# A change to a kernel

A Trainium2 kernel in Tile for eight cores. Each change is traced through the code before it is run; then its result is given, and at the end why.

## The inputs

From the reference program:

~~~python
D_MODEL = 2048
BATCH = 1
SEQ = 256
DEPTH = 2
N_META = 16
GRID_W = 64
GLA_HEADS = 4
GLA_DK = 128
GLA_DV = 256
GLA_RANK = 16
GLA_TAU = 16.0
GLA_CHUNK = 64
NA_HEADS = 16
NA_DH = 64
NA_WIN_H = 8
NA_WIN_W = 16
NA_QB = 16
NA_KB = 32
D_FF = 4 * D_MODEL
DEEPNORM_ALPHA = (2 * DEPTH) ** 0.25
DEEPNORM_BETA = (8 * DEPTH) ** -0.25
LN_EPS = 1e-5
MIX_WIDTH = GLA_HEADS * GLA_DV + NA_HEADS * NA_DH
PROJ_SIZES = (GLA_HEADS * GLA_DK, GLA_HEADS * GLA_DK, GLA_HEADS * GLA_DV, GLA_HEADS * GLA_DV,
              2 * GLA_RANK, NA_HEADS * NA_DH, NA_HEADS * NA_DH, NA_HEADS * NA_DH)
kernel_name = "hybrid_gla_natten_deepnorm_encoder"
_drawn_inputs = setup_float32
def setup_float32(seed: int = 0) -> dict:
    key = jax.random.key(0)
    ks = jax.random.split(key, 14)
    nrm = jax.random.normal
    f32 = jnp.float32
    p_total = sum(PROJ_SIZES)
    return {
        "x": nrm(ks[0], (BATCH, SEQ, D_MODEL), f32),
        "meta": nrm(ks[1], (N_META, D_MODEL), f32),
        "w_in": nrm(ks[2], (DEPTH, D_MODEL, p_total), f32) * D_MODEL ** -0.5,
        "gla_w_up": nrm(ks[3], (DEPTH, 2, GLA_RANK, GLA_HEADS * GLA_DK), f32) * GLA_RANK ** -0.5,
        "gla_b_up": 0.1 * nrm(ks[4], (DEPTH, 2, GLA_HEADS * GLA_DK), f32),
        "gla_norm_w": 1.0 + 0.02 * nrm(ks[5], (DEPTH, GLA_DV), f32),
        "na_rel_bias": 0.1 * nrm(ks[6], (DEPTH, NA_HEADS, 2 * NA_WIN_H - 1, 2 * NA_WIN_W - 1), f32),
        "w_out": nrm(ks[7], (DEPTH, MIX_WIDTH, D_MODEL), f32) * (MIX_WIDTH ** -0.5 * DEEPNORM_BETA),
        "ln1_w": 1.0 + 0.02 * nrm(ks[8], (DEPTH, D_MODEL), f32),
        "ln1_b": 0.02 * nrm(ks[9], (DEPTH, D_MODEL), f32),
        "w_ff1": nrm(ks[10], (DEPTH, D_MODEL, D_FF), f32) * D_MODEL ** -0.5,
        "w_ff2": nrm(ks[11], (DEPTH, D_FF, D_MODEL), f32) * (D_FF ** -0.5 * DEEPNORM_BETA),
        "ln2_w": 1.0 + 0.02 * nrm(ks[12], (DEPTH, D_MODEL), f32),
        "ln2_b": 0.02 * nrm(ks[13], (DEPTH, D_MODEL), f32),
    }
def setup_float32(seed=0):
    import zlib
    import numpy as np
    out = dict(_drawn_inputs(seed))
    spreads = {}
    factors = {'gla_b_up': 6.293, 'gla_norm_w': 8.0, 'na_rel_bias': 8.0}
    for name, (base, spread) in spreads.items():
        noise = np.random.default_rng([zlib.crc32(name.encode()), seed]).standard_normal(out[name].shape)
        drawn = base * np.exp(spread * noise) if base else spread * noise
        out[name] = __import__('jax').numpy.asarray(drawn.astype(out[name].dtype))
    for name, factor in factors.items():
        out[name] = (out[name] * factor).astype(out[name].dtype)
    return out
def setup_inputs():
    return {k: jnp.asarray(v).astype(jnp.bfloat16) for k, v in setup_float32(0).items()}
~~~

## The kernel

This version passes the check below. Parts that the changes do not touch are left out, as marked.

~~~python
from concourse import mybir, bass
AX = ("core_a", "core_b", "hbm")
NC8 = 8
T = 272
TP = 274
NM = 16
D = 2048
KT = 16
DEPTH = 2
ALPHA = (2 * DEPTH) ** 0.25
EPS = 1e-5
NEG = -30000.0
# ... lines 13 to 24 left out
def mk(ap, off, dims):
    return bass.AP(ap.tensor, ap.offset + off, [list(ap.ap[0])] + [list(d) for d in dims])
def kernel(tc, ins, outs):
    nc = tc.nc
    bf = mybir.dt.bfloat16
# ... lines 30 to 32 left out
    OP = mybir.AluOpType
    AXX = mybir.AxisListType.X
    G = [list(range(NC8))]
    V, S, P, PE, SY = nc.vector, nc.scalar, nc.gpsimd, nc.tensor, nc.sync
    out = outs[0]
    with (
# ... lines 39 to 43 left out
        tc.psum_pool(name="pm", bufs=3) as pm,
        tc.psum_pool(name="pa", bufs=3) as pa,
        tc.psum_pool(name="pn", bufs=2) as pn,
        tc.tile_pool(name="dr", bufs=1, space=bass.MemoryType.DRAM) as drp,
    ):
        S.preload_act_table_set("natural_log_exp_and_others")
        gpid = nc.partition_id()
        pid = SY.partition_id()
# ... lines 52 to 59 stand in the diff
        pid2 = V.snap(vpid * 2)
        xtok = cp.tile([128, 2, 256], bf, name="xtok")
        mtok = cp.tile([16, 256], bf, name="mtok")
        SY.dma_start(out=xtok[:], in_=ins["x"][0].rearrange("(a p) d -> p a d", p=128))
        SY.dma_start(out=mtok[:], in_=ins["meta"][:, :])
        ident = cp.tile([128, 128], bf, name="ident")
        P.memset(ident[:], 1.0)
        P.affine_select(out=ident[:], in_=ident[:], pattern=[[1, 128]], compare_op=OP.is_equal, fill=0.0, base=0, channel_multiplier=-1)
        prow = cp.tile([32, 128], bf, name="prow")
        lrow = cp.tile([128, 128], bf, name="lrow")
        wup = cp.tile([32, DEPTH, 2, 128], bf, name="wup")
        V.memset(prow[:], 0.0)
        V.memset(wup[:], 0.0)
        for z in range(2):
# ... lines 74 to 82 stand in the diff
            inc = cc.remote_dma_broadcast_einops(dst, src, remote_sem=cc.sems[i], **{kind: pattern})
            cc.wait_inc(cc.sems[i], inc, acquire=[dst])
        hT = ap.tile([128, KT, TP], bf, name="hT")
# ... lines 86 to 104 stand in the diff
                tc.add_manual_dep(dma.ins, inst.ins.name, mybir.DependencyInfo(mybir.DependencyClass.Sync, mybir.DependencyReason.DATA), reason="pace")
        def chunks_win(l, slot_tag, halves):
            wt = wp.tile([128, KT, NCOL], bf, name=f"win{l}", tag=slot_tag)
            wsrc = ins["w_in"][l].rearrange("(kt p) c -> p kt c", p=128)
            col = {"lr": 3072, "A": colA, "B": colB, "C": colC, "D": colD}
            win[l] = wt
            todo = []
            for n, (o, w) in SEG.items():
                c = col[n]
                nh = 1 if n == "lr" else halves
                st = KT // nh
                for h in range(nh):
                    ks = slice(h * st, h * st + st)
                    src = wsrc[:, ks, c:c + w] if isinstance(c, int) else wsrc[:, ks, bass.ds(c, w)]
                    todo.append((wt[:, ks, o:o + w], src))
            return todo
        def chunks_wout(l):
            wt = wp.tile([128, KT, 256], bf, name=f"wout{l}", tag=f"wout{l}")
            wout[l] = wt
            src = ins["w_out"][l].rearrange("(kt p) c -> p kt c", p=128)
            return [(wt[:, k:k + 8, :], src[:, k:k + 8, :]) for k in range(0, KT, 8)]
        def chunks_ff1(l, tag):
            wt = wp.tile([128, KT, 1024], bf, name=f"ff1{l}", tag=tag)
            wff1[l] = wt
            src = ins["w_ff1"][l].rearrange("(kt p) c -> p kt c", p=128)
            return [(wt[:, k:k + 8, c:c + 256], src[:, k:k + 8, c:c + 256]) for c in range(0, 1024, 256) for k in (0, 8)]
        def chunks_ff2(l, tag):
            wt = wp.tile([128, 8, 2048], bf, name=f"ff2{l}", tag=tag)
            wff2[l] = wt
            src = ins["w_ff2"][l].rearrange("(kt p) c -> p kt c", p=128)
            return [(wt[:, k:k + 1, :], src[:, k:k + 1, :]) for k in range(8)]
        def pump(todo, n, inst=None):
            for _ in range(min(n, len(todo))):
                o, i = todo.pop(0)
                d = SY.dma_start(out=o, in_=i)
                gate(d, inst)
        win = [None, None]
        wout = [None, None]
        wff1 = [None, None]
        wff2 = [None, None]
        q_win0 = chunks_win(0, "s1", 2)
        bts = [None, None]
        def bias_load(l):
            bt = cp.tile([128, 4, 6, 64], bf, name=f"bt{l}", tag="bt")
            bts[l] = bt
            base = ins["na_rel_bias"][:, :, :, :]
            todo = []
            for half in range(2):
                src = bass.AP(base.tensor, base.offset + l * 1860 + (5 - half) * 31 - 48, [[1, 64], [465, 4], [31, 6], [1, 64]])
                for h in range(4):
# ... lines 155 to 163 stand in the diff
        V.memset(lnc[:], 1.0 / D)
        lnm = cp.tile([8, 128], f32, name="lnm")
        V.memset(lnm[:], -1.0 / D)
        epsc = cp.tile([128, 1], f32, name="epsc")
        V.memset(epsc[:], EPS)
        msm = cp.tile([128, 128], bf, name="msm")
        V.memset(msm[:], 1.0 / 256)
        flip = cp.tile([128, 128], bf, name="flip")
# ... lines 172 to 184 left out
        for half in range(2):
            pr = slice(64 * half, 64 * half + 64)
# ... lines 187 to 195 left out
        td = cp.tile([128, 4, 128], bf, name="td")
# ... lines 197 to 199 left out
        C = cp.tile([128, 2 * (T + 1)], f32, name="C")
        V.memset(C[:], 0.0)
        ga = cp.tile([128, 5, 2, 17], f32, name="ga")
        V.memset(ga[:], 0.0)
        onesT = cp.tile([128, 1], f32, name="onesT")
        V.memset(onesT[:], 1.0)
        def lncol(which, l, j):
            return pown[:, 2 * which + l, j:j + 1]
        pp = pa.tile([128, 32], bf, name="pp", tag="pa")
# ... lines 209 to 220 stand in the diff
        pump(q_out0, 99)
        q_ff10 = chunks_ff1(0, "s2")
        pump(q_ff10, 99)
        st_rx = ap.tile([8, 2, T], f32, name="st_rx")
        def layernorm(cc, z, which, l, lo):
            n = T - lo
            zb = t1.tile([128, 2, T], bf, name="zb", tag="zb")
            sq = t1.tile([128, 2, T], bf, name="sq", tag="sq")
            V.tensor_copy(zb[:, :, lo:], z[:, :, lo:])
            S.activation(out=sq[:, :, lo:], in_=z[:, :, lo:], func=ACT.Square)
            st = ap.tile([1, 2, T], f32, name="st", tag="lg")
            for i, src in enumerate((zb, sq)):
                ps = pa.tile([128, 512], f32, name="ps_st", tag="pa")
# ... lines 234 to 240 stand in the diff
            PE.matmul(e2[:, 0:n], lhsT=lnc[:], rhs=st_rx[:, 1, lo:], start=True, stop=True)
            msq = t1.tile([128, T], f32, name="msq", tag="rm")
            rstd = t1.tile([128, T], f32, name="rstd", tag="rstd")
            S.activation(out=msq[:, 0:n], in_=mu[:, 0:n], func=ACT.Square)
            V.scalar_tensor_tensor(out=rstd[:, 0:n], in0=e2[:, 0:n], scalar=EPS, in1=msq[:, 0:n], op0=OP.add, op1=OP.subtract)
            V.tensor_scalar(out=rstd[:, 0:n], in0=rstd[:, 0:n], scalar1=EPS, scalar2=None, op0=OP.max)
            S.activation(out=rstd[:, 0:n], in_=rstd[:, 0:n], func=ACT.Ln)
            S.activation(out=rstd[:, 0:n], in_=rstd[:, 0:n], func=ACT.Exp, scale=-0.5)
# ... lines 249 to 260 left out
        def ln_send(cc, i, z, j, which, l, lo):
            n = T - lo
            zw = tp.tile([128, T], bf, name="zw")
            S.activation(out=zw[:, 0:n], in_=z[:, j, lo:], func=ACT.Copy, scale=lncol(2 * which, l, j))
            send(cc, i, mk(hT[:], j * TP + lo, [[2 * TP, 8], [1, n]]), zw[:, 0:n])
            if j == 0:
                stt["zb"] = t1.tile([128, 2, T], bf, name="zb", tag="zb")
                stt["sq"] = t1.tile([128, 2, T], bf, name="sq", tag="sq")
            V.tensor_copy(stt["zb"][:, j, lo:], z[:, j, lo:])
            S.activation(out=stt["sq"][:, j, lo:], in_=z[:, j, lo:], func=ACT.Square)
        stt = {}
        def ln_stats(cc, i, z, which, l, lo, rows):
            n = T - lo
            st = ap.tile([1, 2, T], f32, name="st", tag="lg")
            for si, src in enumerate((stt["zb"], stt["sq"])):
                ps = pa.tile([128, 512], f32, name="ps_st", tag="pa")
# ... lines 277 to 282 left out
            mmu = PE.matmul(mu[:, 0:n], lhsT=lnm[:], rhs=st_rx[:, 0, lo:], start=True, stop=True)
# ... lines 284 to 292 left out
            if rows:
                sd = t1.tile([2, T], f32, name="sd", tag="rm")
                mr = cp.tile([2, T], bf, name="mr")
                S.activation(out=sd[:], in_=lnv[0:2, :], func=ACT.Exp, scale=0.5)
                V.tensor_scalar(out=sd[:], in0=sd[:], scalar1=id2[:, 1:2], scalar2=None, op0=OP.mult)
                V.scalar_tensor_tensor(out=mr[:], in0=negmu[0:2, :], scalar=id2[:, 0:1], in1=sd[:], op0=OP.mult, op1=OP.add)
            for j in range(2):
                P.tensor_tensor(out=hown[:, j, lo:], in0=z[:, j, lo:], in1=negmu[:, lo:], op=OP.add)
# ... lines 301 to 306 stand in the diff
                V.tensor_copy(hT[:, :, T + i], wcol[:, c:c + 16])
        for l in range(DEPTH):
            last = l == DEPTH - 1
            lo = NM if last else 0
            nt = T - lo
            W = win[l]
            yo = ap.tile([128, 2, T], bf, name="yo")
            def proj(name):
                o, w = UNITS[name]
                ps = pm.tile([128, 512], f32, name="ps_proj", tag="pm")
                for k in range(KT):
                    PE.matmul(ps[0:w, 0:T], lhsT=W[:, k, o:o + w], rhs=hT[:, k, 0:T], start=(k == 0), stop=(l == 0 and k == KT - 1))
                if l == 1:
                    PE.matmul(ps[0:w, 0:T], lhsT=cdr[:, UN.index(name), 0:w], rhs=mr[:], start=False, stop=True)
                return ps
            def evac(dst, ps, scale=1.0, w=128):
                if l == 0:
                    S.activation(out=dst, in_=ps[0:w, 0:T], func=ACT.Copy, scale=scale)
                elif scale == 1.0:
                    V.tensor_tensor(out=dst, in0=ps[0:w, 0:T], in1=rstd_[0:w, :], op=OP.mult)
                else:
                    V.scalar_tensor_tensor(out=dst, in0=ps[0:w, 0:T], scalar=scale, in1=rstd_[0:w, :], op0=OP.mult, op1=OP.mult)
            with tc.If(gpid < 4) as cmp:
                ps_lr = proj("lr")
                lr = tp.tile([32, T], bf, name="lr")
                evac(lr[:], ps_lr, w=32)
                xg = ap.tile([128, 2, T], f32, name="xg", tag="xg")
                lg = ap.tile([128, 2, T], f32, name="lg", tag="lg")
                for z in range(2):
# ... lines 336 to 362 stand in the diff
                V.tensor_tensor(out=ga[:, 4], in0=mk(Ca, 8, [[273, 2], [16, 17]]), in1=mk(Ca, 256, [[273, 2], [0, 17]]), op=OP.subtract)
                gx = tp.tile([128, 5, 2, 17], f32, name="gx")
                S.activation(out=gx[:], in_=ga[:], func=ACT.Abs)
                gb = tp.tile([128, 5, 2, 17], bf, name="gb")
# ... lines 367 to 373 stand in the diff
                for li, SS in enumerate(LEVELS):
                    H, nb, p16 = SS // 2, 256 // SS, SS // 16
                    hb = p16 // 2
                    for z in range(2):
                        for dst, src, late in (((kt_, kd, z == 1), (qt_, qd, z == 0)) if li else ((k0, kd, z == 1), (q0, qd, z == 0))):
                            o = H if late else 0
# ... lines 380 to 412 stand in the diff
                        PE.matmul(FB[:, 2 * s + z, :], lhsT=kd[:, z, 128 * s:128 * s + 128], rhs=qd[:, z, 128 * s:128 * s + 128], start=True, stop=True)
                V.copy_predicated(td[:], mdiag[:].bitcast(u16), FB[:])
                A = [pa.tile([128, 512], f32, name=f"A{i}", tag="pa") for i in range(3)]
                for s in range(2):
                    o = 128 * s
                    for z in range(2):
                        K_, Q_ = kt_[:, 1, z], qt_[:, 1, z]
# ... lines 420 to 432 left out
                PE.matmul(A[0][:, 256:272], lhsT=kt_[:, 3, 0, 0:128], rhs=qt_[:, 3, 0, 256:272], start=True, stop=True)
                PE.matmul(A[1][:, 256:272], lhsT=kt_[:, 3, 0, 128:256], rhs=qt_[:, 3, 0, 256:272], start=True, stop=True)
                PE.matmul(A[2][0:16, 0:256], lhsT=kt_[:, 3, 1, 256:272], rhs=qt_[:, 3, 1, 0:256], start=True, stop=True)
                for z in range(2):
                    PE.matmul(A[2][0:16, 256 + 16 * z:272 + 16 * z], lhsT=kd[:, z, 256:272], rhs=qd[:, z, 256:272], start=True, stop=True)
                asb = ap.tile([128, 3, T], bf, name="asb", tag="asb")
                S.copy(asb[:, 0, :], A[0][:, 0:T])
# ... lines 440 to 450 stand in the diff
                            PE.matmul(ps_o[:, 128 * s:128 * s + 128], lhsT=gvt[:, s, jc], rhs=td[:, 2 * s + z, :], start=(s == 0 and z == 0), stop=False)
                    for z in range(2):
                        PE.matmul(ps_o[:, 256:272], lhsT=gvt[0:16, 2, jc], rhs=tt[:, z, :], start=False, stop=False)
                    PE.matmul(ps_o[:, 0:T], lhsT=gvt[:, 0, jc], rhs=asb[:, 0, :], start=False, stop=False)
                    PE.matmul(ps_o[:, 0:T], lhsT=gvt[:, 1, jc], rhs=asb[:, 1, :], start=False, stop=False)
                    PE.matmul(ps_o[:, 0:256], lhsT=gvt[0:16, 2, jc], rhs=asb[0:16, 2, 0:256], start=False, stop=True)
# ... lines 457 to 468 stand in the diff
                nk = ap.tile([128, 2, T], bf, name="nk", tag="kd")
                nq = ap.tile([128, 2, T], bf, name="nq", tag="qd")
                nvt = ap.tile([128, 3, 256], bf, name="nvt", tag="gvt")
                pem = ap.tile([16, 4, 16], bf, name="pem")
                pes = []
                def softmax(sp, dst, np_, n):
                    nmx = tp.tile([128, 1], f32, name="nmx")
                    V.tensor_reduce(out=nmx[0:np_], in_=sp[0:np_, 0:n], axis=AXX, op=OP.max, negate=True)
                    sm = tp.tile([128, 1], f32, name="sm")
                    S.activation(out=dst, in_=sp[0:np_, 0:n], func=ACT.Exp, bias=nmx[0:np_], accum_out=sm[0:np_])
                    V.reciprocal(sm[0:np_], sm[0:np_])
                    V.tensor_scalar(out=dst, in0=dst, scalar1=sm[0:np_], scalar2=None, op0=OP.mult)
# ... lines 481 to 487 stand in the diff
                        pr = slice(64 * hh, 64 * hh + 64)
                        for qt in range(2):
                            sp = pa.tile([128, 512], f32, name="sp", tag="pa")
                            PE.matmul(sp[:, 0:T], lhsT=nq[pr, j, 16 + 128 * qt:144 + 128 * qt], rhs=nk[pr, j, :], start=True, stop=False)
                            bsl = bt[:, 2 * j + hh, 2 - 2 * qt:6 - 2 * qt, :].rearrange("p a b -> p (a b)")
                            PE.matmul(sp[:, 16:T], lhsT=flip[:], rhs=bsl, start=False, stop=True)
                            softmax(sp, pe4[:, hh, qt], 128, T)
                        if not last:
# ... lines 496 to 504 stand in the diff
                    PE.transpose(pv[0:16, 2, :], nvT[:, 0:16], ident[:])
# ... lines 506 to 529 stand in the diff
                set_wb(0, l)
                z1 = ap.tile([128, 2, T], f32, name="z1", tag="z")
                for j in range(2):
                    ps = pm.tile([128, 512], f32, name="ps_mix", tag="pm")
                    for ki, k in enumerate((*range(0, 16, 2), *range(1, 16, 2))):
                        mm = PE.matmul(ps[:, 0:nt], lhsT=wout[l][:, k, 128 * j:128 * j + 128], rhs=ex[:, k, lo:], start=(ki == 0), stop=(ki == 15))
                        if l == 0 and j == 0 and ki == 0:
                            q_pre = chunks_ff2(0, "s3")
                            pump(q_pre, 2, mm)
                    V.scalar_tensor_tensor(out=z1[:, j, lo:], in0=hown[:, j, lo:], scalar=ALPHA, in1=ps[:, 0:nt], op0=OP.mult, op1=OP.add)
                    ln_send(cc, 2 + j, z1, j, 0, l, lo)
                ln_stats(cc, 4, z1, 0, l, lo, False)
            u = ap.tile([128, 8, T], bf, name="u", tag="u")
            for m in range(8):
                ps = pm.tile([128, 512], f32, name="ps_ff1", tag="pm")
                for k in range(KT):
                    mm = PE.matmul(ps[:, 0:nt + 2], lhsT=wff1[l][:, k, 128 * m:128 * m + 128], rhs=hT[:, k, lo:], start=(k == 0), stop=(k == KT - 1))
# ... lines 547 to 555 stand in the diff
                rl = tp.tile([128, T], f32, name="rl", tag="arg")
                V.scalar_tensor_tensor(out=rl[:, 0:nt], in0=negmu[:, lo:], scalar=cd[:, 0:1], in1=ps[:, 0:nt], op0=OP.mult, op1=OP.add)
                V.tensor_tensor(out=rl[:, 0:nt], in0=rl[:, 0:nt], in1=rstd_[:, lo:], op=OP.mult)
                S.activation(out=rl[:, 0:nt], in_=rl[:, 0:nt], func=ACT.Relu, bias=cd[:, 1:2])
                S.activation(out=u[:, m, lo:], in_=rl[:, 0:nt], func=ACT.Square)
# ... lines 561 to 584 stand in the diff
                    cdc = cp.tile([128, 14], bf, name="cdc")
# ... lines 586 to 592 stand in the diff
                    for ui, (o, w) in enumerate(UNITS.values()):
                        PE.transpose(pcr[:, ui, 0:w], cdc[0:w, 2 * ui:2 * ui + 2], ident[0:w, 0:w])
# ... lines 595 to 612 stand in the diff
            for g in range(0, KT, 8):
                po = pa.tile([128, 8, 128], bf, name="po", tag="pa")
                for i in range(8):
                    PE.transpose(po[:, i, :], hT[:, g + i, 16 + 128 * qt:144 + 128 * qt], ident[:])
                if g == 0:
                    V.tensor_copy(ob[:, 0:1024], po[:].rearrange("p a b -> p (a b)"))
                else:
                    S.copy(ob[:, 1024:2048], po[:].rearrange("p a b -> p (a b)"))
            SY.dma_start(out=out[0, 128 * qt:128 * qt + 128, :], in_=ob[:])
~~~

## The check

Each version is built for the chip and then run in the instruction-level simulator with its race detector on. The run must end, and the outputs must be finite and agree with the reference within bounds. A version can fail by a data race, a semaphore race, a deadlock, NaN or inf, wrong values, a read of memory that it has not written, or a refusal by the build. The simulator fills memory that was never written with NaN and refuses most reads of bytes that still belong to an earlier tile. Tile gives a tile its slot at its first write; tiles of one tag take their slots in the order in which the code first writes them, while other ready work may be reordered; a deadlock over slots is found when the kernel is built. The race detector takes semaphore waits and drains, with what follows from them, as order. Queue order serves between TensorE's matmuls and transposes, except in the row-tile case below; on another engine it does not order a compute instruction's write after an earlier compute instruction's read, whatever the distance. It also counts as data races, when nothing orders them, two engines on one PSUM bank and 32-partition quadrant, reads included; two matmuls from different row tiles of one tiling mode into one bank and quadrant; and two Pool instructions in which different Q7 cores both read or both write the same 16 partitions, the cores being counted from each operand's start partition. A wait on an engine's compute instruction covers its earlier compute instructions. Most reads of SBUF or PSUM bytes last written under another tensor's name are refused, padding included.

## Change 1, to the kernel above

~~~diff
--- before.py
+++ after.py
@@ -52,8 +52,8 @@
         grp = pid // 4
         hq = pid % 4
         hn = pid // 5 + pid // 6 + pid // 7
-        colA = SY.snap(hq * 256 + grp * 4128 + 1024)
-        colB = SY.snap(hq * 256 + grp * 1056 + 2048)
+        colA = SY.snap(hq * 256 + grp * 2080 + 1024)
+        colB = SY.snap(hq * 256 + grp * 3104 + 2048)
         colC = SY.snap(hq * 128 + hn * 128 + grp * 4128)
         colD = SY.snap(hq * 128 + hn * 128 + grp * 3744 + 512)
         vpid = V.partition_id()
@@ -74,9 +74,6 @@
             S.dma_start(out=wup[16 * z:16 * z + 16, :, z, :], in_=ins["gla_w_up"][:, z].rearrange("l r p -> r l p"))
         S.dma_start(out=prow[16:20, :], in_=ins["gla_norm_w"][:, :].rearrange("l (j p) -> (l j) p", p=128))
         S.dma_start(out=prow[20:24, :], in_=ins["gla_b_up"][:, :, :].rearrange("l z p -> (l z) p"))
-        LN = ("ln1_w", "ln1_b", "ln2_w", "ln2_b")
-        for i, n in enumerate(LN):
-            S.dma_start(out=lrow[32 * i:32 * i + 32, :], in_=ins[n][:, :].rearrange("l (f p) -> (l f) p", p=128))
         def coll(outs_, n):
             return tc.collective(replica_groups=G, shared_outs=outs_, sems=n)
         def send(cc, i, dst, src, pattern="R p f -> S p R f", kind="repeat"):
@@ -86,19 +83,20 @@
         ex = ap.tile([128, 16, T], bf, name="ex", tag="ex")
         hown = ap.tile([128, 2, T], f32, name="hown")
         h0 = t1.tile([128, 2, T], bf, name="h0", tag="zb")
-        with coll([hT[:]], 2) as cc:
+        with coll([hT[:]], 1) as cc:
             for j in range(2):
                 pt = pa.tile([128, T], bf, name="pt", tag="pa")
                 f = slice(128 * j, 128 * j + 128)
                 PE.transpose(pt[:, 16:144], xtok[:, 0, f], ident[:])
                 PE.transpose(pt[:, 144:272], xtok[:, 1, f], ident[:])
                 PE.transpose(pt[:, 0:16], mtok[:, f], ident[0:16, 0:16])
-                V.tensor_copy(h0[:, j, :], pt[:])
-                send(cc, j, mk(hT[:], j * TP, [[2 * TP, 8], [1, T]]), h0[:, j, :])
-                S.copy(hown[:, j, :], pt[:])
+                (V.tensor_copy if j else S.copy)(h0[:, j, :], pt[:])
+                (S.copy if j else V.tensor_copy)(hown[:, j, :], pt[:])
+            send(cc, 0, mk(hT[:], 0, [[2 * TP, 8], [TP, 2], [1, T]]), h0[:], "R p j f -> S p R j f")
+            trig0 = cc.triggers[-1]
         NCOL = 800
-        SEG = {"lr": (0, 32), "C": (32, 128), "D": (160, 128), "B": (288, 256), "A": (544, 256)}
-        UNITS = {"lr": (0, 32), "C": (32, 128), "D": (160, 128), "B0": (288, 128), "B1": (416, 128), "A0": (544, 128), "A1": (672, 128)}
+        SEG = {"lr": (0, 32), "C": (32, 128), "D": (160, 128), "A": (288, 256), "B": (544, 256)}
+        UNITS = {"lr": (0, 32), "C": (32, 128), "D": (160, 128), "A0": (288, 128), "A1": (416, 128), "B0": (544, 128), "B1": (672, 128)}
         UN = list(UNITS)
         def gate(dma, inst):
             if inst is not None:
@@ -155,9 +153,13 @@
                     sh = bass.AP(src.tensor, src.offset + 465 * h, [[1, 64], [31, 6], [1, 64]])
                     todo.append((bt[64 * half:64 * half + 64, h], sh))
             return todo
-        pump(q_win0, 5)
+        pump(q_win0, 1)
+        pump(q_win0, 6, trig0)
         pump(bias_load(0), 99)
         pump(q_win0, 99)
+        LN = ("ln1_w", "ln1_b", "ln2_w", "ln2_b")
+        for i, n in enumerate(LN):
+            SY.dma_start(out=lrow[32 * i:32 * i + 32, :], in_=ins[n][:, :].rearrange("l (f p) -> (l f) p", p=128))
         ones_b = cp.tile([128, 1], bf, name="ones_b")
         V.memset(ones_b[:], 1.0)
         lnc = cp.tile([8, 128], f32, name="lnc")
@@ -209,12 +211,6 @@
         PE.transpose(pp[:], prow[:], ident[0:32, 0:32])
         pcol = cp.tile([128, 32], f32, name="pcol")
         V.tensor_copy(pcol[:], pp[:])
-        pl = pa.tile([128, 128], bf, name="pl", tag="pa")
-        PE.transpose(pl[:], lrow[:], ident[:])
-        wcol = cp.tile([128, 128], bf, name="wcol")
-        V.tensor_copy(wcol[:], pl[:])
-        pown = cp.tile([128, 8, 2], f32, name="pown")
-        V.tensor_copy(pown[:], wcol[:].rearrange("p (a f) -> p a f", f=16)[:, :, bass.ds(pid2, 2)])
         id2 = cp.tile([2, 2], f32, name="id2")
         V.tensor_copy(id2[:], ident[0:2, 0:2])
         q_out0 = chunks_wout(0)
@@ -234,7 +230,7 @@
                 for j in range(2):
                     PE.matmul(ps[0:1, 0:n], lhsT=ones_b[:], rhs=src[:, j, lo:], start=(j == 0), stop=(j == 1))
                 V.tensor_copy(st[:, i, lo:], ps[0:1, 0:n])
-            send(cc, 2, st_rx[:, :, lo:], st[:, :, lo:], "R p a f -> S (R p) a f")
+            send(cc, 1, st_rx[:, :, lo:], st[:, :, lo:], "R p a f -> S (R p) a f")
             mu = pa.tile([128, 512], f32, name="mu", tag="pa")
             e2 = pa.tile([128, 512], f32, name="e2", tag="pa")
             PE.matmul(mu[:, 0:n], lhsT=lnc[:], rhs=st_rx[:, 0, lo:], start=True, stop=True)
@@ -301,6 +297,10 @@
                 P.tensor_tensor(out=hown[:, j, lo:], in0=hown[:, j, lo:], in1=rstd_[:, lo:], op=OP.mult)
                 P.tensor_scalar(out=hown[:, j, lo:], in0=hown[:, j, lo:], scalar1=lncol(2 * which, l, j), scalar2=lncol(2 * which + 1, l, j), op0=OP.mult, op1=OP.add)
             return mr, mmu
+        def warm(n, rhs):
+            for _ in range(n):
+                wps = pn.tile([128, 512], f32, name="wps", tag="pn")
+                PE.matmul(wps[:], lhsT=ident[:], rhs=rhs, start=True, stop=True)
         def set_wb(which, l):
             for i in range(2):
                 c = (2 * which + i) * 32 + 16 * l
@@ -336,27 +336,26 @@
                     psg = pa.tile([128, 512], f32, name="psg", tag="pa")
                     PE.matmul(psg[:, 0:T], lhsT=wup[:, l, z, :], rhs=lr[:], start=True, stop=True)
                     i = 20 + 2 * l + z
+                    V.tensor_scalar(out=lg[:, z, :], in0=psg[:, 0:T], scalar1=pcol[:, i:i + 1], scalar2=-80.0, op0=OP.add, op1=OP.max)
+                    S.activation(out=lg[:, z, :], in_=lg[:, z, :], func=ACT.Exp, scale=-1.0)
+                    S.activation(out=lg[:, z, :], in_=lg[:, z, :], func=ACT.Ln, bias=1.0)
                     V.tensor_scalar(out=xg[:, z, :], in0=psg[:, 0:T], scalar1=pcol[:, i:i + 1], scalar2=-159.0, op0=OP.add, op1=OP.max)
-                S.activation(out=lg[:], in_=xg[:], func=ACT.Abs)
-                S.activation(out=lg[:], in_=lg[:], func=ACT.Exp, scale=-1.0)
-                S.activation(out=lg[:], in_=lg[:], func=ACT.Ln, bias=1.0)
-                V.scalar_tensor_tensor(out=lg[:], in0=xg[:], scalar=0.0, in1=lg[:], op0=OP.min, op1=OP.subtract)
                 for z in range(2):
+                    V.scalar_tensor_tensor(out=lg[:, z, :], in0=lg[:, z, :], scalar=-1.0, in1=xg[:, z, :], op0=OP.mult, op1=OP.min)
                     V.tensor_tensor_scan(out=C[:, 273 * z + 1:273 * z + 273], data0=mk(onesT[:], 0, [[0, T]]), data1=lg[:, z, :], initial=0.0, op0=OP.mult, op1=OP.add)
                 ps_q = proj("C")
-                q2 = ap.tile([128, 2, T], bf, name="q2", tag="q2")
-                evac(q2[:, 0, :], ps_q, 128.0 ** -0.5)
-                S.copy(q2[:, 1, :], q2[:, 0, :])
+                qq = ap.tile([128, T], bf, name="qq")
+                evac(qq[:], ps_q, 128.0 ** -0.5)
                 ps_k = proj("D")
                 kk = ap.tile([128, T], bf, name="kk")
                 evac(kk[:], ps_k)
                 Ca = C[:]
                 dg = tp.tile([128, 2, T], f32, name="arg", tag="arg")
-                V.tensor_tensor(out=mk(dg[:], 0, [[T, 2], [16, 17], [1, 16]]), in0=mk(Ca, 1, [[T, 2], [16, 17], [1, 16]]), in1=mk(Ca, 8, [[273, 2], [16, 17], [0, 16]]), op=OP.subtract)
                 E = ap.tile([128, 4, T], bf, name="E")
-                S.activation(out=mk(E[:], 0, [[3 * T, 2], [1, T]]), in_=dg[:], func=ACT.Exp, scale=1.0 / 16)
-                S.activation(out=E[:, 2, :], in_=dg[:, 0, :], func=ACT.Exp, scale=-1.0 / 16)
-                S.activation(out=E[:, 1, :], in_=dg[:, 1, :], func=ACT.Exp, scale=-1.0 / 16)
+                for z in range(2):
+                    V.tensor_tensor(out=mk(dg[:], z * T, [[16, 17], [1, 16]]), in0=mk(Ca, T * z + 1, [[16, 17], [1, 16]]), in1=mk(Ca, 273 * z + 8, [[16, 17], [0, 16]]), op=OP.subtract)
+                    S.activation(out=E[:, z, :], in_=dg[:, z, :], func=ACT.Exp, scale=(1.0 - 2 * z) / 16)
+                    S.activation(out=E[:, 2 + z, :], in_=dg[:, z, :], func=ACT.Exp, scale=(2 * z - 1.0) / 16)
                 for li, SS in enumerate(LEVELS):
                     nb, p16 = 256 // SS, SS // 16
                     V.tensor_tensor(out=mk(ga[:], li * 34, [[17, 2], [p16, nb], [1, p16]]), in0=mk(Ca, 8, [[273, 2], [SS, nb], [16, p16]]), in1=mk(Ca, SS // 2, [[273, 2], [SS, nb], [0, p16]]), op=OP.subtract)
@@ -367,7 +366,7 @@
                 S.activation(out=gb[:], in_=gx[:], func=ACT.Exp, scale=-1.0 / 16)
                 qd = ap.tile([128, 2, T], bf, name="qd")
                 kd = ap.tile([128, 2, T], bf, name="kd")
-                V.tensor_tensor(out=qd[:], in0=E[:, 0:2, :], in1=q2[:], op=OP.mult)
+                V.tensor_tensor(out=qd[:], in0=E[:, 0:2, :], in1=mk(qq[:], 0, [[0, 2], [1, T]]), op=OP.mult)
                 V.tensor_tensor(out=kd[:], in0=E[:, 2:4, :], in1=mk(kk[:], 0, [[0, 2], [1, T]]), op=OP.mult)
                 kt_ = ap.tile([128, 4, 2, T], bf, name="kt_", tag="u")
                 qt_ = ap.tile([128, 4, 2, T], bf, name="qt_", tag="z")
@@ -380,33 +379,10 @@
                             dd = [[SS, nb], [16, hb], [1, 16]]
                             (V if src is kd else P).tensor_tensor(out=mk(dst[:], (2 * max(li - 1, 0) + z) * T + o, dd), in0=mk(src[:], z * T + o, dd), in1=mk(gb[:], (2 * li + z) * 17 + (hb if late else 0), [[p16, nb], [1, hb], [0, 16]]), op=OP.mult)
                 for z in range(2):
-                    for dst, src, late in ((kt_, kd, z == 1), (qt_, qd, z == 0)):
+                    for dst, src, late in ((qt_, qd, z == 0), (kt_, kd, z == 1)):
                         o, nb = (256, 1) if late else (0, 16)
                         dd = [[16, nb], [1, 16]]
-                        (V if src is kd else P).tensor_tensor(out=mk(dst[:], (6 + z) * T + o, dd), in0=mk(src[:], z * T + o, dd), in1=mk(gb[:], (8 + z) * 17 + o // 16, [[1, nb], [0, 16]]), op=OP.mult)
-                rr = ap.tile([128, 2, T], f32, name="rr")
-                rm = ap.tile([128, 2, T], f32, name="rmx")
-                sr = ap.tile([128, 2, T], f32, name="sr")
-                for j in range(2):
-                    evac(rr[:, j], proj(f"B{j}"))
-                P.tensor_scalar(out=rm[:], in0=rr[:], scalar1=-80.0, scalar2=None, op0=OP.max)
-                S.activation(out=rm[:], in_=rm[:], func=ACT.Exp, scale=-1.0)
-                S.activation(out=rm[:], in_=rm[:], func=ACT.Ln, bias=1.0)
-                S.activation(out=rm[:], in_=rm[:], func=ACT.Exp, scale=-1.0)
-                for j in range(2):
-                    c = 16 + 2 * l + j
-                    P.tensor_scalar(out=sr[:, j], in0=rr[:, j], scalar1=pcol[:, c:c + 1], scalar2=None, op0=OP.mult)
-                P.tensor_tensor(out=sr[:], in0=sr[:], in1=rm[:], op=OP.mult)
-                vT = ap.tile([128, 2, T], bf, name="vT")
-                for j in range(2):
-                    evac(vT[:, j], proj(f"A{j}"))
-                pv = pn.tile([128, 3, 256], bf, name="pv", tag="pn")
-                for j in range(2):
-                    for i, (c0, cn) in enumerate(((0, 128), (128, 128), (256, 16))):
-                        PE.transpose(pv[0:cn, i, 128 * j:128 * j + 128], vT[:, j, c0:c0 + cn], ident[:])
-                gvt = ap.tile([128, 3, 256], bf, name="gvt")
-                V.tensor_copy(gvt[:, 0:2, :], pv[:, 0:2, :])
-                S.copy(gvt[0:16, 2, :], pv[0:16, 2, :])
+                        V.tensor_tensor(out=mk(dst[:], (6 + z) * T + o, dd), in0=mk(src[:], z * T + o, dd), in1=mk(gb[:], (8 + z) * 17 + o // 16, [[1, nb], [0, 16]]), op=OP.mult)
                 FB = pn.tile([128, 4, 128], f32, name="FB", tag="pn")
                 for s in range(2):
                     for z in range(2):
@@ -440,11 +416,21 @@
                 V.tensor_copy(asb[:, 1, :], A[1][:, 0:T])
                 S.copy(asb[0:16, 2, 0:256], A[2][0:16, 0:256])
                 V.copy_predicated(tt[:], mdiag[0:16, 0:2, 0:16].bitcast(u16), A[2][0:16, 256:288].rearrange("p (a b) -> p a b", a=2))
+                vT = ap.tile([128, 2, T], bf, name="vT")
+                for j in range(2):
+                    evac(vT[:, j], proj(f"A{j}"))
+                pv = pn.tile([128, 3, 256], bf, name="pv", tag="pn")
+                for j in range(2):
+                    for i, (c0, cn) in enumerate(((0, 128), (128, 128), (256, 16))):
+                        PE.transpose(pv[0:cn, i, 128 * j:128 * j + 128], vT[:, j, c0:c0 + cn], ident[:])
+                gvt = ap.tile([128, 3, 256], bf, name="gvt")
+                V.tensor_copy(gvt[:, 0:2, :], pv[:, 0:2, :])
+                S.copy(gvt[0:16, 2, :], pv[0:16, 2, :])
                 ms = pn.tile([128, 512], f32, name="ms", tag="pn")
                 pso = []
                 for j in range(2):
                     jc = slice(128 * j, 128 * j + 128)
-                    ps_o = pm.tile([128, 512], f32, name="ps_o", tag="pm")
+                    ps_o = pa.tile([128, 512], f32, name="ps_o", tag="pa")
                     pso.append(ps_o)
                     for s in range(2):
                         for z in range(2):
@@ -457,12 +443,23 @@
                     osq = tp.tile([128, T], bf, name="osq")
                     S.activation(out=osq[:], in_=ps_o[:, 0:T], func=ACT.Square)
                     PE.matmul(ms[:, 0:T], lhsT=msm[:], rhs=osq[:], start=(j == 0), stop=(j == 1))
-                    V.tensor_tensor(out=sr[:, j], in0=ps_o[:, 0:T], in1=sr[:, j], op=OP.mult)
-                rs = t1.tile([128, T], f32, name="rs", tag="rstd")
-                S.activation(out=rs[:], in_=ms[:, 0:T], func=ACT.Ln, bias=epsc[:])
-                S.activation(out=rs[:], in_=rs[:], func=ACT.Exp, scale=-0.5)
-                for j in range(2):
-                    V.tensor_tensor(out=yo[:, j], in0=sr[:, j], in1=rs[:], op=OP.mult)
+                lr1 = ap.tile([128, 2, T], f32, name="lr1", tag="rmx")
+                sr = ap.tile([128, 2, T], f32, name="sr")
+                rr = ap.tile([128, 2, T], f32, name="rr")
+                for j in range(2):
+                    evac(rr[:, j], proj(f"B{j}"))
+                    c = 16 + 2 * l + j
+                    V.tensor_scalar(out=lr1[:, j], in0=rr[:, j], scalar1=-80.0, scalar2=None, op0=OP.max)
+                    S.activation(out=lr1[:, j], in_=lr1[:, j], func=ACT.Exp, scale=-1.0)
+                    S.activation(out=lr1[:, j], in_=lr1[:, j], func=ACT.Ln, bias=1.0)
+                    P.tensor_scalar(out=rr[:, j], in0=rr[:, j], scalar1=pcol[:, c:c + 1], scalar2=None, op0=OP.mult)
+                lms = t1.tile([128, T], f32, name="lms", tag="rstd")
+                S.activation(out=lms[:], in_=ms[:, 0:T], func=ACT.Ln, bias=epsc[:])
+                for j in range(2):
+                    V.tensor_tensor(out=sr[:, j], in0=pso[j][:, 0:T], in1=rr[:, j], op=OP.mult)
+                    V.scalar_tensor_tensor(out=lr1[:, j], in0=lms[:], scalar=0.5, in1=lr1[:, j], op0=OP.mult, op1=OP.add)
+                    S.activation(out=lr1[:, j], in_=lr1[:, j], func=ACT.Exp, scale=-1.0)
+                    V.tensor_tensor(out=yo[:, j], in0=sr[:, j], in1=lr1[:, j], op=OP.mult)
             with cmp.Else():
                 bias_mask(l)
                 bt = bts[l]
@@ -481,7 +478,7 @@
                 for j in range(2):
                     evac(nk[:, j], proj("CD"[j]))
                 for j in range(2):
-                    evac(nq[:, j], proj(f"B{j}"), 0.125)
+                    evac(nq[:, j], proj(f"A{j}"), 0.125)
                     pe4 = ap.tile([128, 2, 2, T], bf, name=f"pe{j}", tag=("rr", "rmx")[j])
                     pes.append(pe4)
                     for hh in range(2):
@@ -496,9 +493,21 @@
                             sp = pa.tile([128, 512], f32, name="spm", tag="pa")
                             PE.matmul(sp[0:16, 0:16], lhsT=nq[pr, j, 0:16], rhs=nk[pr, j, 0:16], start=True, stop=True)
                             softmax(sp, pem[:, 2 * j + hh], 16, 16)
+                pts = [ap.tile([128, 2, 3, T], bf, name=f"pts{j}", tag=("stage", "pts1")[j]) for j in range(2)]
+                def ptrans(j):
+                    for hh in range(2):
+                        pT = pn.tile([128, 3, T], bf, name="pT", tag="pn")
+                        for qt in range(2):
+                            for i, (c0, cn) in enumerate(((16, 128), (144, 128), (0, 16))):
+                                PE.transpose(pT[0:cn, i, 16 + 128 * qt:144 + 128 * qt], pes[j][:, hh, qt, c0:c0 + cn], ident[:])
+                        if not last:
+                            PE.transpose(pT[0:16, 2, 0:16], pem[:, 2 * j + hh], ident[0:16, 0:16])
+                        V.tensor_copy(pts[j][:, hh, 0:2, 16:], pT[:, 0:2, 16:])
+                        S.copy(pts[j][0:16, hh, 2, lo:], pT[0:16, 2, lo:])
                 for j in range(2):
                     nvT = tp.tile([128, T], bf, name="nvT")
-                    evac(nvT[:], proj(f"A{j}"))
+                    evac(nvT[:], proj(f"B{j}"))
+                    ptrans(j)
                     pv = pn.tile([128, 3, 128], bf, name="pvn", tag="pn")
                     PE.transpose(pv[:, 0, :], nvT[:, 16:144], ident[:])
                     PE.transpose(pv[:, 1, :], nvT[:, 144:272], ident[:])
@@ -506,24 +515,22 @@
                     vc = slice(128 * j, 128 * j + 128)
                     S.copy(nvt[:, 0:2, vc], pv[:, 0:2, :])
                     S.copy(nvt[0:16, 2, vc], pv[0:16, 2, :])
-                for j in range(2):
-                    pts = ap.tile([128, 2, 3, T], bf, name=f"pts{j}", tag=("stage", "pts1")[j])
-                    ynps = pm.tile([128, 512], f32, name="ynps", tag="pm")
+                    ynps = pa.tile([128, 512], f32, name="ynps", tag="pa")
                     for hh in range(2):
                         pr = slice(64 * hh, 64 * hh + 64)
-                        pT = pn.tile([128, 3, T], bf, name="pT", tag="pn")
-                        for qt in range(2):
-                            for i, (c0, cn) in enumerate(((16, 128), (144, 128), (0, 16))):
-                                PE.transpose(pT[0:cn, i, 16 + 128 * qt:144 + 128 * qt], pes[j][:, hh, qt, c0:c0 + cn], ident[:])
-                        if not last:
-                            PE.transpose(pT[0:16, 2, 0:16], pem[:, 2 * j + hh], ident[0:16, 0:16])
-                        V.tensor_copy(pts[:, hh, 0:2, 16:], pT[:, 0:2, 16:])
-                        S.copy(pts[0:16, hh, 2, lo:], pT[0:16, 2, lo:])
                         vr = slice(128 * j + 64 * hh, 128 * j + 64 * hh + 64)
-                        PE.matmul(ynps[pr, lo:T], lhsT=nvt[0:16, 2, vr], rhs=pts[0:16, hh, 2, lo:], start=True, stop=False)
+                        PE.matmul(ynps[pr, lo:T], lhsT=nvt[0:16, 2, vr], rhs=pts[j][0:16, hh, 2, lo:], start=True, stop=False)
                         for i in range(2):
-                            PE.matmul(ynps[pr, 16:T], lhsT=nvt[:, i, vr], rhs=pts[:, hh, i, 16:], start=False, stop=(i == 1))
+                            PE.matmul(ynps[pr, 16:T], lhsT=nvt[:, i, vr], rhs=pts[j][:, hh, i, 16:], start=False, stop=(i == 1))
                     S.copy(yo[:, j, lo:], ynps[:, lo:T])
+            if l == 0:
+                pl = pa.tile([128, 128], bf, name="pl", tag="pa")
+                PE.transpose(pl[:], lrow[:], ident[:])
+                wcol = cp.tile([128, 128], bf, name="wcol")
+                V.tensor_copy(wcol[:], pl[:])
+                pown = cp.tile([128, 8, 2], f32, name="pown")
+                V.tensor_copy(pown[:], wcol[:].rearrange("p (a f) -> p a f", f=16)[:, :, bass.ds(pid2, 2)])
+            warm(9, td[:].rearrange("p a b -> p (a b)"))
             with coll([ex[:], hT[:], st_rx[:]], 5) as cc:
                 for j in range(2):
                     send(cc, j, mk(ex[:], j * T + lo, [[2 * T, 8], [1, nt]]), yo[:, j, lo:])
@@ -547,9 +554,10 @@
                     if k == 0:
                         if l == 0:
                             if m == 0:
-                                q_pre.extend(bias_load(1))
                                 q_pre.extend(chunks_win(1, "s1", 2))
                                 q_pre.extend(chunks_wout(1))
+                            if m == 1:
+                                pump(bias_load(1), 99, mm)
                             pump(q_pre, 2 if m > 1 else 0, mm)
                 cd = tp.tile([128, 2], f32, name="cd")
                 V.tensor_copy(cd[:], ps[:, nt:nt + 2])
@@ -561,24 +569,31 @@
             with coll([ex[:], hT[:], st_rx[:]], 4 if last else 5) as cc:
                 stg = ap.tile([128, 2, 8, T], bf, name="stg", tag="stage")
                 z2 = ap.tile([128, 2, T], f32, name="z2", tag="z")
+                def sum_piece(j):
+                    ps = pm.tile([128, 512], f32, name="ps_sum", tag="pm")
+                    for r in range(8):
+                        PE.matmul(ps[:, 0:nt], lhsT=ident[:], rhs=ex[:, 8 * j + r, lo:], start=(r == 0), stop=(r == 7))
+                    V.scalar_tensor_tensor(out=z2[:, j, lo:], in0=hown[:, j, lo:], scalar=ALPHA, in1=ps[:, 0:nt], op0=OP.mult, op1=OP.add)
+                    if not last:
+                        ln_send(cc, 1 + 2 * j, z2, j, 1, l, lo)
                 for j in range(2):
                     for r in range(8):
                         ft = 2 * r + j
                         ps = pm.tile([128, 512], f32, name="ps_ff2", tag="pm")
                         for k in range(8):
-                            mm = PE.matmul(ps[:, 0:nt], lhsT=wff2[l][:, k, 128 * ft:128 * ft + 128], rhs=u[:, k, lo:], start=(k == 0), stop=(k == 7))
+                            mmf = mm = PE.matmul(ps[:, 0:nt], lhsT=wff2[l][:, k, 128 * ft:128 * ft + 128], rhs=u[:, k, lo:], start=(k == 0), stop=(k == 7))
                             if k == 0 and l == 0:
-                                if j == 0 and r < 6:
-                                    pump(q_pre, 2 if r % 2 else 1, mm)
-                                if j == 1 and r == 0:
-                                    q_pre.extend(chunks_ff1(1, "s2"))
-                                if j == 1 and 0 < r < 5:
+                                if j == 0 and r < 3:
                                     pump(q_pre, 1, mm)
+                                if j == 1 and 0 < r < 3:
+                                    pump(q_pre, 1, mm)
+                        if j == 1 and r == 5:
+                            sum_piece(0)
                         if r % 2 == 0:
                             V.tensor_copy(stg[:, j, r, lo:], ps[:, 0:nt])
                         else:
                             S.copy(stg[:, j, r, lo:], ps[:, 0:nt])
-                    send(cc, j, ex[:, 8 * j:8 * j + 8, lo:], stg[:, j, :, lo:], "R p S f -> S p R f", "rearrange")
+                    send(cc, 2 * j, ex[:, 8 * j:8 * j + 8, lo:], stg[:, j, :, lo:], "R p S f -> S p R f", "rearrange")
                 mr = None
                 if not last:
                     cdr = cp.tile([2, 7, 128], bf, name="cdr")
@@ -586,7 +601,9 @@
                     pcd = pa.tile([128, 14], f32, name="pcd", tag="pa")
                     for ui, (o, w) in enumerate(UNITS.values()):
                         for k in range(KT):
-                            PE.matmul(pcd[0:w, 2 * ui:2 * ui + 2], lhsT=win[1][:, k, o:o + w], rhs=mk(wcol[:], 64 + 16 * l + k, [[32, 2]]), start=(k == 0), stop=(k == KT - 1))
+                            mc = PE.matmul(pcd[0:w, 2 * ui:2 * ui + 2], lhsT=win[1][:, k, o:o + w], rhs=mk(wcol[:], 64 + 16 * l + k, [[32, 2]]), start=(k == 0), stop=(k == KT - 1))
+                            if ui == 0 and k == 0:
+                                tc.add_manual_dep(mc.ins, mmf.ins.name, mybir.DependencyInfo(mybir.DependencyClass.NoSync, mybir.DependencyReason.DATA), reason="order")
                     V.tensor_copy(cdc[0:32, 0:2], pcd[0:32, 0:2])
                     V.tensor_copy(cdc[:, 2:14], pcd[:, 2:14])
                     pcr = pa.tile([2, 7, 128], bf, name="pcr", tag="pa")
@@ -595,18 +612,12 @@
                     V.tensor_copy(cdr[:, 0, 0:32], pcr[:, 0, 0:32])
                     V.tensor_copy(cdr[:, 1:4], pcr[:, 1:4])
                     S.copy(cdr[:, 4:7], pcr[:, 4:7])
-                for j in range(2):
-                    ps = pm.tile([128, 512], f32, name="ps_sum", tag="pm")
-                    for r in range(8):
-                        PE.matmul(ps[:, 0:nt], lhsT=ident[:], rhs=ex[:, 8 * j + r, lo:], start=(r == 0), stop=(r == 7))
-                    V.scalar_tensor_tensor(out=z2[:, j, lo:], in0=hown[:, j, lo:], scalar=ALPHA, in1=ps[:, 0:nt], op0=OP.mult, op1=OP.add)
-                    if not last:
-                        ln_send(cc, 2 + j, z2, j, 1, l, lo)
+                sum_piece(1)
                 if last:
                     layernorm(cc, z2, 1, l, lo)
                 else:
                     mr, mmu = ln_stats(cc, 4, z2, 1, l, lo, True)
-                    pump(q_pre, 99, mmu)
+                    pump(q_pre + chunks_ff1(1, "s2"), 99, mmu)
                     pump(chunks_ff2(1, "s3"), 99, mmu)
         for qt in range(2):
             ob = ap.tile([128, D], bf, name="ob", tag="stage" if qt == 0 else "ex")
~~~

### Trace

1. Hunks in order.
- colA and colB swap their group-1 offsets.
- The lrow loads leave the ACT queue.
- The first collective becomes one send on one semaphore, and `trig0` is kept. SEG/UNITS exchange A and B.
- Early pumps are gated on `trig0`; the lrow loads join the SP queue.
- pl/wcol/pown move behind the `If` at l == 0.
- layernorm sends on sem 1. `warm` is added (tag pn).
- GLA decay is done per z. q2 becomes `qq`, dg/E go per z, and the last kt_/qt_ products go to V.
- The B and A projections move later; ps_o and ynps move from pm to pa. The gate is computed through lr1/lms.
- NA exchanges A and B and gains `ptrans`.
- Prefetch order, `sum_piece`, sem numbers and a NoSync edge change.

2. Columns. The section starts are q 0, k 512, v 1024, r 2048, lr 3072, naq 3104, nak 4128, nav 5152. For grp 1, colA = 2080 + 1024 = 3104 and colB = 3104 + 2048 = 5152. So A is naq and B is nav, while GLA keeps A = v and B = r. NA now has `evac(nq[:, j], proj(f"A{j}"), 0.125)` and `nvT` from `B{j}`, which agrees. cdr is indexed by `UN.index(name)`, and pcd and pcr enumerate the same UNITS, with C, D, A0 in `cdr[:, 1:4]`. All seven slots are filled.

3. First send. Source h0 is [128,2,272]; dst is `[[2*TP,8],[TP,2],[1,T]]`, so R j f covers row 2R+j, as the two old sends did. Each half of h0 and hown is written by ACT or V before use. Both engines read one pt bank; Tile serialises same-bank pairs of two engines.

4. `trig0`. Could the gated loads wait in a circle? The trigger needs h0, hence xtok and mtok, both issued on SP earlier in the code. Peers need no weights in order to be ready. q_win0 has 1+2·4 = 9 chunks: 1, then 6 gated, then the 8 bias loads, then 2. No cycle. What `cc.triggers` holds is not shown; gate uses only `.ins.name`.

5. lrow, wcol, pown. Who reads them before the new place? set_wb and ln_send come after it, layernorm and pcd later still. lrow's 4×32 rows are all loaded. pid2 is a V snap; colA, an SP snap, is likewise used after the `If`, in chunks_win(1).

6. Decay. lg = max(x,−80), then exp(−lg) ≤ e^80 ≈ 5.5e34, finite in fp32, and Ln(1+·) = softplus(−x). Then `lg*-1 min xg`: since −softplus(−x) ≤ x, the min keeps the log-sigmoid; below −80 it takes x down to −159. The result is right.

7. dg and E. Old source offset T·z+1 gives 1 and 273, and the new lines give the same; the subtrahend 273z+8 matches. z = 0 writes E0 at +1/16 and E2 at −1/16; z = 1 writes E1 at −1/16 and E3 at +1/16. The old `3*T` step filled rows 0 and 3 at +1/16. Identical. qq broadcasts with step 0 as kk already does.

8. kt_/qt_. The final products use offset (6+z)·T; the level products reach row 2·2+1 = 5. The bytes are disjoint, and Tile orders V against Pool.

9. PSUM in GLA. pa has 3 slots: A0 to A2 are read out by the asb copies and `copy_predicated(tt...)`, then ps_o0 and ps_o1 take two slots and stay until the sr products. Do the B projections need pa? No, they use pm. pn: FB is released by td's copy, pv by the gvt copies, and ms stays until Ln. At most two are live. No slot cycle.

10. Gate. lr1 = ln(1+e^−r); rr becomes r·w on Pool after V's read of rr, an edge Tile tracks. Then lr1 += 0.5·ln(ms+eps), and Exp(−lr1) = sigmoid(r)·rsqrt. yo = o·r·w times that. The sr product has one PSUM input. lms takes tag rstd; could it displace rstd_ before the layer-1 evacs read it? It cannot: `rstd_` is a tile of pool `ap` with a tag of its own, while lms is in pool `t1`, so the two share no slot.

11. NA. `pts` handles are made early, but slots come at the first write in ptrans. pem and pes for both j are complete by then. pT is 3·272·2 = 1632 bytes, one bank; its read columns are written, 0:16 of row 2 by the pem transpose when lo = 0. ynps now shares pa with sp, whose hh = 1 matmul is on row tile 64. Could two row tiles meet in a bank? The slot is released only after softmax read sp on V and ACT, so the ynps writer waits for those matmuls.

12. `warm`. Operands: ident [128,128] and td flattened to 512 columns, 2 KiB fp32, one bank. Nine wps turn over two slots; writer to writer is TensorE with K = 128, where the Trainium skill says matmuls complete in program order. td's initialisation lies in left-out lines 197 to 199. Yet td is filled only under mdiag and was read whole as a matmul operand, so GLA cores need it initialised, in code before the branch that all cores run. Nothing reads wps.

13. Prefetch. After the mix, q_pre holds 6 ff2 chunks; +9 win +2 wout = 17. m = 2..7 pump 12, leaving 3 win and 2 wout. j = 0, r = 0..2 pump the 3 win; j = 1, r = 1,2 pump the 2 wout. ff2(0) is complete at m = 4, before its matmuls; win[1] before pcd; wout[1] before layer 1. bias_load(1) at m = 1 comes after bt 0's last reader. ff1(1) loads at the end, wff1[1] then being set.

14. Semaphores. Layer 0: ff2 sends use 0 and 2, ln sends 1 and 3, stats 4, of 5. Last: 0, 2, 1 and 3 of 4. Each is used once per collective.

15. sum_piece(0) at j = 1, r = 5 reads ex 0..7 while send 2 fills 8..15: disjoint. pm: ps_ff2 r = 4, r = 5 and ps_sum make three. Its ln_send writes peers' hT early: may a peer still read hT in ff1? X's sum needs send 0 from every core, which follows stg, hence all of u, hence every ff1 matmul there. That chain of waits orders it. Waiting on sem 1 needs only peers' send 0, never send 2, so even an in-order wait cannot lock. The last sum is sum_piece(1), so stt's zb and sq are complete before ln_stats.

16. The NoSync edge makes mc follow mmf, which precedes it in code on TensorE: no cycle.

17. Weighing. No fault follows from the printed lines. The riskiest new access is the early remote write into hT, closed by the dependence of send 0 on all ff1 matmuls. What remains open is the unseen `cc.triggers` object. The version is expected to pass.

Verdict before the run: it passes the check (chance of passing: 82 in 100).

### Result

The version passed the check.

## Why change 1 passed

A near version read memory that it had not written, or went out of bounds:

~~~text
concourse.bass_interp.WorkerFailure: Worker process crashed during simulation: 1 (exit code 1), 2 (exit code 1), 3 (exit code 1), 4 (exit code 1), 5 (exit code 1), 6 (exit code 1), 7 (exit code 1), 8 (exit code 1)
Worker 1 raised RuntimeError: Attempt to read data for sbuf tensor win1_985 (id: 110) accessed memory that's potentially conflicting with
- win0_171 (line 107, id: 16)
(The other workers' errors are in this exception's `raised`, and on stderr.)
~~~

From that version to this one (the hunks that bear on the fault; 9 others are left out):

~~~diff
--- before.py
+++ after.py
@@ -552,8 +555,9 @@
                         if l == 0:
                             if m == 0:
-                                q_pre.extend(bias_load(1))
                                 q_pre.extend(chunks_win(1, "s1", 2))
                                 q_pre.extend(chunks_wout(1))
-                            pump(q_pre, 2 if m > 0 else 0, mm)
+                            if m == 1:
+                                pump(bias_load(1), 99, mm)
+                            pump(q_pre, 2 if m > 1 else 0, mm)
                 cd = tp.tile([128, 2], f32, name="cd")
                 V.tensor_copy(cd[:], ps[:, nt:nt + 2])
@@ -578,13 +582,11 @@
                         ps = pm.tile([128, 512], f32, name="ps_ff2", tag="pm")
                         for k in range(8):
-                            mm = PE.matmul(ps[:, 0:nt], lhsT=wff2[l][:, k, 128 * ft:128 * ft + 128], rhs=u[:, k, lo:], start=(k == 0), stop=(k == 7))
+                            mmf = mm = PE.matmul(ps[:, 0:nt], lhsT=wff2[l][:, k, 128 * ft:128 * ft + 128], rhs=u[:, k, lo:], start=(k == 0), stop=(k == 7))
                             if k == 0 and l == 0:
-                                if j == 0 and r < 5:
+                                if j == 0 and r < 3:
                                     pump(q_pre, 1, mm)
-                                if j == 1 and r == 0:
-                                    q_pre.extend(chunks_ff1(1, "s2"))
-                                if j == 1 and 0 < r < 4:
+                                if j == 1 and 0 < r < 3:
                                     pump(q_pre, 1, mm)
-                        if j == 1 and r == 4:
+                        if j == 1 and r == 5:
                             sum_piece(0)
                         if r % 2 == 0:
@@ -600,5 +602,7 @@
                     for ui, (o, w) in enumerate(UNITS.values()):
                         for k in range(KT):
-                            PE.matmul(pcd[0:w, 2 * ui:2 * ui + 2], lhsT=win[1][:, k, o:o + w], rhs=mk(wcol[:], 64 + 16 * l + k, [[32, 2]]), start=(k == 0), stop=(k == KT - 1))
+                            mc = PE.matmul(pcd[0:w, 2 * ui:2 * ui + 2], lhsT=win[1][:, k, o:o + w], rhs=mk(wcol[:], 64 + 16 * l + k, [[32, 2]]), start=(k == 0), stop=(k == KT - 1))
+                            if ui == 0 and k == 0:
+                                tc.add_manual_dep(mc.ins, mmf.ins.name, mybir.DependencyInfo(mybir.DependencyClass.NoSync, mybir.DependencyReason.DATA), reason="order")
                     V.tensor_copy(cdc[0:32, 0:2], pcd[0:32, 0:2])
                     V.tensor_copy(cdc[:, 2:14], pcd[:, 2:14])
@@ -614,5 +618,5 @@
                 else:
                     mr, mmu = ln_stats(cc, 4, z2, 1, l, lo, True)
-                    pump(q_pre, 99, mmu)
+                    pump(q_pre + chunks_ff1(1, "s2"), 99, mmu)
                     pump(chunks_ff2(1, "s3"), 99, mmu)
         for qt in range(2):
~~~

The place that could most easily break is layer 0's reuse of tag `s1`. `win[1]` takes the slot of `win0`, and the `pcd` matmuls read every segment of `win[1]`, so all nine chunks must be issued in code before that loop.

In the near version `q_pre` held 6 ff2, 8 bias, 9 win and 2 wout chunks, 25 in all. `pump(q_pre, 2 if m > 0 else 0, mm)` took 14, exactly the ff2 and bias chunks. `r < 5` and `0 < r < 4` took 5 + 3 = 8 win chunks. The ninth, in the printed `SEG` order B's second K half, stayed queued until `pump(q_pre, 99, mmu)`, after `pcd`. Those bytes still belonged to `win0`, which fits the message's pair, win1 against win0; the count leaves only that chunk, which unit B0 is the first to read, at k = 8, though the message gives no offset.

Here `pump(bias_load(1), 99, mm)` takes the bias loads out of the queue. `q_pre` holds 17; m = 2 to 7 issue 12 (6 ff2, 6 win), `r < 3` the last 3 win and `0 < r < 3` the 2 wout. All of `win[1]` is then written before `pcd`.

The deciding rule is the check's and the message's: most reads of bytes still belonging to an earlier tile are refused, and the `pcd` matmuls' read of `win[1]` is one of them. The NoSync edge from `mmf` orders only TensorE and loads nothing.

On a chip. No chip run of this version is shown, and a pass in the simulator leaves that open.

The trace in hindsight. Step 13 decided it. Its count of 17 chunks, 12 pumped, then 3 win and 2 wout, recounts correctly, and it concludes that `win[1]` is complete before `pcd`, which is the very thing the near version broke. The closing step instead named the remote write into `hT` as riskiest; its chain through send 0 holds in the code.



Step 12 rested on left-out lines for the initial contents of `td`, and step 4 on the unseen `cc.triggers` object. The pass settles both for the simulator, along with the doubts over pool slots and semaphore numbers.

To carry over. When a change alters the contents or pace of a shared prefetch queue, count the chunks issued up to the first reader of the new tile and confirm that its last chunk is among them; a later flush of the queue comes too late.
